# A change to a kernel

A Trainium2 kernel in raw Bass for eight cores. Each change is traced through the code before it is run; then its result is given, and at the end why.

## The inputs

From the reference program:

~~~python
D_MODEL = 2048
BATCH = 1
SEQ = 512
DEPTH = 1
D_RNN = 2048
RNN_BLOCKS = 16
RNN_BLOCK = D_RNN // RNN_BLOCKS
RNN_CONV = 4
LRU_C = 8.0
D_CONV = 2048
CONF_WIDTH = 31
MEM_LEN = 256
XA_HEADS = 4
XA_HEAD_DIM = D_MODEL // XA_HEADS
N_KEYS = 128
N_EXPERTS = N_KEYS * N_KEYS
PEER_HEADS = 8
PEER_KEY_DIM = 128
PEER_HALF = PEER_KEY_DIM // 2
PEER_TOPK = 16
PEER_HK = PEER_HEADS * PEER_TOPK
PEER_TOKEN_BLOCK = 128
DN_ALPHA = (2 * DEPTH) ** 0.25
DN_BETA = (8 * DEPTH) ** -0.25
LN_EPS = 1e-5
IN_WIDTH = 2 * D_RNN + 2 * D_CONV + 2 * D_MODEL
IN_SPLITS = (D_RNN, 2 * D_RNN, 2 * D_RNN + D_CONV, 2 * D_RNN + 2 * D_CONV, 2 * D_RNN + 2 * D_CONV + D_MODEL)
kernel_name = 'hybrid_rglru_conformer_peer_deepnorm'
~~~

The reference program's inputs, by name, type and shape, before any split over the cores:

~~~text
x: float32 [1, 512, 2048]
mem: float32 [1, 256, 2048]
w_in: float32 [1, 2048, 12288]
b_in: float32 [1, 12288]
rnn_conv_w: float32 [1, 4, 2048]
rnn_conv_b: float32 [1, 2048]
rnn_w_a: float32 [1, 16, 128, 128]
rnn_b_a: float32 [1, 2048]
rnn_w_x: float32 [1, 16, 128, 128]
rnn_b_x: float32 [1, 2048]
rnn_lambda: float32 [1, 2048]
w_rnn_out: float32 [1, 2048, 2048]
conf_dw_w: float32 [1, 31, 2048]
conf_dw_b: float32 [1, 2048]
conf_ln_g: float32 [1, 2048]
conf_ln_b: float32 [1, 2048]
w_conf_out: float32 [1, 2048, 2048]
b_conf_out: float32 [1, 2048]
w_mix_out: float32 [1, 2048, 2048]
ln1_g: float32 [1, 2048]
ln1_b: float32 [1, 2048]
xa_w_q: float32 [1, 2048, 2048]
xa_w_k: float32 [1, 2048, 2048]
xa_w_v: float32 [1, 2048, 2048]
xa_w_o: float32 [1, 2048, 2048]
ln2_g: float32 [1, 2048]
ln2_b: float32 [1, 2048]
peer_w_q: float32 [1, 2048, 1024]
peer_sub_keys: float32 [1, 2, 128, 64]
peer_u: float32 [1, 16384, 2048]
peer_v: float32 [1, 16384, 2048]
ln3_g: float32 [1, 2048]
ln3_b: float32 [1, 2048]
~~~

## The kernel

This version passes the check below. Parts that the changes do not touch are left out, as marked.

~~~python
from contextlib import ExitStack
import concourse.bass as bass
from concourse import mybir
F32 = mybir.dt.float32
F32R = mybir.dt.float32r
U32 = mybir.dt.uint32
ACT = mybir.ActivationFunctionType
ALU = mybir.AluOpType
AX_X = mybir.AxisListType.X
CORES = 8
P = 128
D = 2048
HALF = D // 2
SEQ = 512
OWN = SEQ // CORES
KC = D // P
HK = KC // 2
BANK = 512
M = 256
RNN_K, CONF_K = 4, 31
WIN = 96
HALO = WIN - OWN
HEADS, HD = 4, 512
HC = HD // P
PH, NK, TOPK, PKH = 8, 128, 16, 64
# ... lines 26 to 37 left out
IDENT, PAIRS, ONES, DIAG, STACK = range(5)
# ... lines 39 to 53 stand in the diff
class Count:
    def __init__(self, sem, known):
        self.sem, self.known, self.values = sem, known, {}
    def mark(self, name):
        assert name not in self.values, name
        self.values[name] = len(self.values) + 1
        return 1
    def at(self, name):
        return self.known[name] if self.known else 1
def mixer_order():
    names = ("cg0", "ca0"), ("cg1", "ca1"), ("gr", "grnn", "gconf", "rnn", "cfo")
# ... lines 65 to 87 stand in the diff
    top = ExitStack()
    counts = {}
    with top:
        def sb(name, shape, dt=F32, ctx=top):
            return ctx.enter_context(nc.sbuf_tensor(name, shape, dt))
        def sem(name):
            return top.enter_context(nc.semaphore(name))
# ... lines 95 to 97 left out
        psum = top.enter_context(nc.psum_tensor("psum", [P, 8, BANK], F32))
# ... lines 99 to 104 left out
        decay = sb("decay", [P, 2 * KC])
# ... lines 106 to 136 stand in the diff
        spread = sb("act_spread", [P, OWN * OWN], ctx=dctx)
        x_rows = sb("x_rows", [P, D], F32R, dctx)
# ... lines 139 to 145 stand in the diff
                ("experts", QUAD), ("exp", TOPK), ("gates", QUAD)))
        i16u, posu, place_u = ([sb(f"pick_{n}{g}", [P, w], U32, dctx) for g in range(PARTS)] for n, w in (
            ("i16u", 2 * TOPK), ("posu", TOPK), ("place_u", 2 * TOPK)))
        rows = sb("expert_rows", [P, OWN], U32, dctx)
        gates = sb("expert_gates", [P, OWN], ctx=dctx)
        total = sb("gate_total", [P, 3 * PARTS], ctx=dctx)
        iota_f = sb("iota_f", [P, TOPK], ctx=dctx)
        iota_u = sb("iota_u", [P, TOPK], U32, dctx)
# ... lines 154 to 156 left out
        t1, t2, gfm = tm
        sp = [cst[:, k * KC:(k + 1) * KC] for k in range(8)]
        *cst_sum, conf_mean, conf_sd = (cstat[:, k * OWN:(k + 1) * OWN] for k in range(4))
# ... lines 160 to 166 stand in the diff
        KEY_BANKS = (0, 1, 6, 0)
# ... lines 168 to 174 left out
        V, A, E, G = count("vector_done"), count("scalar_done"), count("tensor_done"), count("pool_done")
        tile_used = count("tile_used")
# ... lines 177 to 194 stand in the diff
        def tile(t):
            return ring[place[t]]
        def in_ring(eng, t):
# ... lines 198 to 204 stand in the diff
                k = int(name[-1])
                for n, start, w in ((OWN, 0, BANK), (HALO, BANK, M)):
                    for b in range(P // n):
                        part = src[k * HALF + b * w:k * HALF + (b + 1) * w]
                        eng.dma_start(dst[b * n:(b + 1) * n, start:start + w], part.unsqueeze(0).to_broadcast([n, w]))\
                           .then_inc(row_in[name], 16)
                return
            src = dram["rows"][ROWS.index(name)]
            for k in range(2):
                eng.dma_start(dst[k * OWN:(k + 1) * OWN, :],
                              src[k * HALF:(k + 1) * HALF].unsqueeze(0).to_broadcast([OWN, HALF]))\
                   .then_inc(row_in[name], 16)
        with nc.Block() as block:
# ... lines 218 to 254 stand in the diff
                        sp.dma_start(keys, dram["keys"]).then_inc(keys_in, 16)
                sp.wait_ge(A.sem, A.at("x2_hi"))
                sp.wait_ge(V.sem, V.at("x2_lo"))
# ... lines 258 to 261 left out
                for b in range(2):
                    sp.wait_ge(V.sem, V.at(f"ln3_x{b}"))
                    sp.dma_start(dram["out"][:, b * BANK:(b + 1) * BANK], xres[:, b * BANK:(b + 1) * BANK])\
                      .then_inc(out_sent, 16)
                sp.wait_ge(out_sent, 32)
            @block.gpsimd
            def _(pool):
                pool.memset(eps[:, :], EPS).then_inc(G.sem, G.mark("eps"))
                pool.memset(xp[:, 0:RNN_K - 1], 0.0).then_inc(G.sem, G.mark("pad"))
# ... lines 271 to 277 left out
                for g in range(2 * OWN):
                    if g < OWN and g % QUADS == 0:
                        pool.wait_ge(V.sem, V.at(f"rows{g // QUADS}"))
                    if g < SLOTS_ALL:
                        pool.wait_ge(tile_used.sem, tile_used.at(last[g]))
                    else:
                        old = g - SLOTS_ALL
                        if old < OWN:
                            pool.wait_ge(V.sem, V.at(f"dot{old}_1"))
                        else:
                            pool.wait_ge(E.sem, E.at(f"down{old - OWN}"))
                    t = g % OWN
                    pool.indirect_dma_start(ring[g % SLOTS_ALL][:, :], None, dram["peer_u" if g < OWN else "peer_v"],
                                            bass.IndirectOffsetOnAxis(ap=rows[:, t:t + 1], axis=0))\
                        .then_inc(gathered[g % SLOTS_ALL], 16)
            @block.tensor
            def _(pe):
                def square_tile(p, lhs, t, first, last, w=HALF):
# ... lines 296 to 301 left out
                    ins.then_inc(tile_used.sem, tile_used.mark(t))
                def window_tile(t):
                    in_ring(pe, t)
# ... lines 305 to 316 stand in the diff
                def transposes(name, src, p, halves_of=None):
                    for j in range(HK):
                        if halves_of and j % 4 == 0:
                            pe.wait_ge(V.sem, V.at(f"{halves_of}{j // 4}"))
# ... lines 321 to 342 stand in the diff
                    for to, start, matrix in ((win_own["cg"], 0, IDENT), (win_halo["cg"], BANK, DIAG)):
                        for j in range(to.shape[-1] // P):
                            ins = pe.matmul(to[:, j * P:(j + 1) * P], t2[:, start + j * P:start + (j + 1) * P],
                                            square[matrix], start=True, stop=True)
                    ins.then_inc(E.sem, E.mark(f"T_c{k}"))
# ... lines 348 to 351 left out
                def lru_out(k):
# ... lines 353 to 369 stand in the diff
                    if c == 12:
                        conf_stat(1)
                    for i, t in enumerate(SLOTS[c]):
# ... lines 373 to 376 left out
                        n, k = t
# ... lines 378 to 384 stand in the diff
                            square_tile(2, r1[0][:, at(k)], t, k == 0, k == KC - 1)
                        elif n == "rnn":
# ... lines 387 to 398 left out
                def norm_row(n, i, p):
                    pe.wait_ge(ln_in, 32)
                    row = 2 * (n - 1) + i
# ... lines 402 to 564 left out
                for n in range(OWN):
# ... lines 566 to 573 left out
                    for k in range(2):
                        i = 2 * n + k
                        if i >= 3:
                            pe.wait_ge(V.sem, V.at(f"dot{(i - 3) // 2}_{(i - 3) % 2}"))
# ... lines 578 to 582 left out
                        ins.then_inc(E.sem, E.mark(f"row{n}_{k}"))
# ... lines 584 to 587 left out
                for n in range(OWN):
# ... lines 589 to 591 left out
                    pe.wait_ge(gathered[g % SLOTS_ALL], 16 * (g // SLOTS_ALL + 1))
                    for b in range(2):
                        for k in range(2):
                            ins = pe.matmul(psum[k * OWN:(k + 1) * OWN, b, :], spread[:, n * OWN:(n + 1) * OWN],
                                            ring[g % SLOTS_ALL][:, k * HALF + b * BANK:k * HALF + (b + 1) * BANK],
                                            start=n == 0, stop=n == OWN - 1)
                    ins.then_inc(E.sem, E.mark(f"down{n}"))
# ... lines 599 to 604 stand in the diff
                       .then_inc(A.sem, A.mark(f"th_c{k}"))
                def window_in(k):
                    act.wait_ge(E.sem, E.at(f"T_c{k}"))
                    for i, (n, src, w) in enumerate(((OWN, win_own["cg"], BANK), (HALO, win_halo["cg"], M))):
                        to = HALO if n == OWN else 0
                        win = cwin[:, :].rearrange("p (b j h t) -> p b j h t", b=P // n, h=2, t=WIN)
# ... lines 611 to 622 stand in the diff
                        act.wait_ge(V.sem, V.at(f"own{c - 1}"))
# ... lines 624 to 635 left out
                    act.activation(sq[:, :], sq[:, :], ACT.Sqrt, scale=-1.0).then_inc(A.sem, A.mark(f"root{c}"))
# ... lines 637 to 670 stand in the diff
                    if c == 11:
                        act.wait_ge(V.sem, V.at("gconf"))
                        act.dma_start(xres[:, :], dram["x_own"]).then_inc(res_in, 16)
                        act.activation(t2[:, :], t2[:, :], ACT.Tanh, scale=0.5).then_inc(A.sem, A.mark("th_conf"))
# ... lines 675 to 682 left out
                    if c == 11:
                        act.wait_ge(V.sem, V.at("conf_center"))
                        act.activation(r1[1][:, :], r1[0][:, :], ACT.Square).then_inc(A.sem, A.mark("conf_sq"))
# ... lines 686 to 700 left out
                act.wait_ge(tile_used.sem, tile_used.at(("mix", KC - 1)))
                first_bank("x1_fm", t2, 0)
                act.wait_ge(tile_used.sem, tile_used.at(("q", KC - 1)))
# ... lines 704 to 706 left out
                def keys_out(j):
                    act.wait_ge(tile_used.sem, tile_used.at(("k", HEAD_CHUNKS[j * HC + HC - 1])))
# ... lines 709 to 724 left out
                def p_mem_in(g):
                    act.wait_ge(E.sem, E.at(f"pm{g}_0"))
                    act.activation(pm_t[:, g * D:g * D + HALF], pair(1), ACT.Copy).then_inc(A.sem, A.mark(f"pm{g}_0"))
# ... lines 728 to 740 left out
                act.wait_ge(tile_used.sem, tile_used.at(("v", HK - 1)))
# ... lines 742 to 746 left out
                act.wait_ge(tile_used.sem, tile_used.at(("xo", KC - 1)))
                first_bank("x2_fm", t2, 0)
                act.activation(x2_hi[:, :], xres[:, :], ACT.Copy).then_inc(A.sem, A.mark("x2_hi"))
# ... lines 750 to 752 left out
                act.wait_ge(tile_used.sem, tile_used.at(("pq", HK - 1)))
                act.activation(t1[:, P:BANK], psum[:, 3, P:], ACT.Copy).then_inc(A.sem, A.mark("pq_tm_others"))
                act.wait_ge(E.sem, E.at("T_pq_others"))
                act.activation(pq_fm[:, P:BANK], psum[:, 5, P:], ACT.Copy).then_inc(A.sem, A.mark("pq_fm_others"))
# ... lines 757 to 768 left out
            def _(dve):
# ... lines 770 to 782 stand in the diff
                           .then_inc(V.sem, V.mark(f"{n}{k}"))
                    dve.wait_ge(V.sem, V.at(f"ca{k}"))
                    dve.wait_ge(A.sem, A.at(f"th_c{k}"))
# ... lines 786 to 792 stand in the diff
                        dve.wait_ge(G.sem, G.at("pad"))
                    dve.scalar_tensor_tensor(xp[:, RNN_K - 1:], xr_bank, col("b_xr", c), mask[:, :],
                                             ALU.add, ALU.mult).then_inc(V.sem, V.mark(f"xp{c}"))
                def lru_conv(c):
                    for k in range(1, RNN_K):
                        if k == 1:
                            dve.wait_ge(V.sem, V.at(f"xp{c}"))
                            dve.wait_ge(A.sem, A.at(f"conv{c}_0"))
                        else:
# ... lines 802 to 807 stand in the diff
                def weights_of(name, h, k=0):
# ... lines 809 to 818 left out
                def lru_second(c, taps):
# ... lines 820 to 835 left out
                    if c < HK:
                        dve.tensor_copy(hown[:, at(c)], la[:, SEQ - OWN:]).then_inc(V.sem, V.mark(f"own{c}"))
# ... lines 838 to 842 left out
                def second_bank(name, dst, p, scale=None):
                    if scale is None:
                        ins = dve.tensor_copy(dst[:, BANK:2 * BANK], psum[:, 2 * p + 1, :])
# ... lines 846 to 851 stand in the diff
                own(dve.scalar_tensor_tensor(ab, lam, -1.0, lam, ALU.mult, ALU.max), "sp_abs")
# ... lines 853 to 868 left out
                dve.wait_ge(mask_in, 16)
# ... lines 870 to 881 stand in the diff
                        dve.tensor_tensor(t1[:, :], pair(3), xres[:, :], ALU.add).then_inc(V.sem, V.mark("grnn"))
                    if c == 11:
                        dve.wait_ge(tile_used.sem, tile_used.at(("gconf", KC - 1)))
                        dve.wait_ge(row_in["b_gconf"], 32)
                        dve.tensor_tensor(t2[:, :], pair(3), xres[:, :], ALU.add).then_inc(V.sem, V.mark("gconf"))
                        dve.tensor_reduce(cst_sum[0], r1[0][:, :].rearrange("p (s t) -> p t s", t=OWN), AX_X, ALU.add)\
                           .then_inc(V.sem, V.mark("conf_sum0"))
                    if c == 12:
                        dve.wait_ge(A.sem, A.at("conf_sq"))
                        dve.tensor_reduce(cst_sum[1], r1[1][:, :].rearrange("p (s t) -> p t s", t=OWN), AX_X, ALU.add)\
# ... lines 892 to 898 stand in the diff
                        own(dve.tensor_scalar(xres[:, :], xres[:, :], GELU_A, 1.0, ALU.mult, ALU.add), "gr_poly")
                        dve.tensor_tensor(xres[:, :], xres[:, :], gfm[:, :], ALU.mult).then_inc(V.sem, V.mark("gr_arg"))
# ... lines 901 to 907 left out
# ... lines 908 to 916 stand in the diff
# ... lines 917 to 927 left out
                dve.wait_ge(tile_used.sem, tile_used.at(("cfo", KC - 1)))
# ... lines 929 to 933 left out
                dve.wait_ge(tile_used.sem, tile_used.at(("rnn", KC - 1)))
# ... lines 935 to 937 left out
                dve.tensor_tensor(t1[:, :], t1[:, :], cwq, ALU.add).then_inc(V.sem, V.mark("merged"))
# ... lines 939 to 961 left out
                dve.wait_ge(tile_used.sem, tile_used.at(("mix", KC - 1)))
# ... lines 963 to 967 left out
                dve.wait_ge(tile_used.sem, tile_used.at(("q", KC - 1)))
# ... lines 969 to 971 left out
                def keys_out(j):
                    dve.wait_ge(tile_used.sem, tile_used.at(("k", HEAD_CHUNKS[j * HC + HC - 1])))
# ... lines 974 to 989 left out
                def p_mem_in(g):
                    dve.wait_ge(E.sem, E.at(f"pm{g}_1"))
                    dve.tensor_copy(pm_t[:, g * D + HALF:(g + 1) * D], pair(2)).then_inc(V.sem, V.mark(f"pm{g}_1"))
# ... lines 993 to 1002 left out
                dve.wait_ge(tile_used.sem, tile_used.at(("v", KC - 1)))
# ... lines 1004 to 1006 left out
                dve.wait_ge(tile_used.sem, tile_used.at(("xo", KC - 1)))
# ... lines 1008 to 1016 left out
                dve.wait_ge(tile_used.sem, tile_used.at(("pq", 1)))
                dve.tensor_copy(t1[:, 0:P], psum[:, 2, 0:P]).then_inc(V.sem, V.mark("pq_tm_first"))
                dve.wait_ge(E.sem, E.at("T_pq_first"))
                dve.tensor_copy(pq_fm[:, 0:P], psum[:, 4, 0:P]).then_inc(V.sem, V.mark("pq_fm_first"))
                def top16(name, searches):
                    for k in range(2):
                        for what in ("max", "index", "drop"):
                            if k and what == "drop":
                                continue
                            for n, (first, rest, s_out, i_out) in enumerate(searches):
# ... lines 1027 to 1034 left out
                                ins.then_inc(V.sem, V.mark(f"{name}_{what}{k}_{n}"))
                            dve.wait_ge(V.sem, V.at(f"{name}_{what}{k}_{len(searches) - 1}"))
                def pick_experts(g):
                    dve.wait_ge(E.sem, E.at(f"key_scores{g}"))
# ... lines 1039 to 1045 stand in the diff
                    sums = cand[:, g * TOPK ** 2:(g + 1) * TOPK ** 2]
# ... lines 1047 to 1076 left out
                def expert_gates(g):
# ... lines 1078 to 1081 left out
                    for k in range(2):
                        half = slice(k * OWN, (k + 1) * OWN)
                        dve.tensor_scalar(wide_g[g][half, k * TOPK:(k + 1) * TOPK], gate_e[g][half, :], inverse[half, :], 0.5,
                                          ALU.mult, ALU.mult)\
                           .then_inc(V.sem, V.mark(f"gates{g}" if k else f"gates_first{g}"))
                for g in range(PARTS - 1):
                    pick_experts(g)
                for t in range(OWN):
                    if t == EARLY_DOTS:
# ... lines 1091 to 1094 left out
                        dve.tensor_copy(gates[:, :], psum[:, 1, 0:OWN]).then_inc(V.sem, V.mark("gates_t"))
                    dve.wait_ge(gathered[t % SLOTS_ALL], 16 * (t // SLOTS_ALL + 1))
                    for k in range(2):
                        i = 2 * t + k
                        dve.wait_ge(E.sem, E.at(f"row{t}_{k}"))
                        if t:
                            dve.wait_ge(V.sem, V.at(f"dot{t - 1}_{k}"))
                        dve.scalar_tensor_tensor(junk[k][:, :], ring[t % SLOTS_ALL][:, k * HALF:(k + 1) * HALF], 1.0,
                                                 pair(1 + i % 3), ALU.mult, ALU.mult,
                                                 accum_out=dots[:, k * OWN + t:k * OWN + t + 1])\
                           .then_inc(V.sem, V.mark(f"dot{t}_{k}"))
# ... lines 1106 to 1127 left out
def kernel(**inputs):
# ... lines 1129 to 1140 left out
    def features(v):
        return np.ascontiguousarray(v.reshape(v.shape[0], -1, P).transpose(2, 1, 0))
# ... lines 1143 to 1177 left out
    for n in range(CORES):
        window = x[n * OWN:n * OWN + SEQ]
        real = (np.arange(SEQ) >= SEQ - OWN * (n + 1)).astype(np.float32)
# ... lines 1181 to 1184 left out
        consts = np.concatenate([eye, (token[:, None] == token[None]).astype(np.float32) / D,
                                 np.full((P, P), 1.0 / D, np.float32), diag, stack], axis=1)
# ... lines 1187 to 1193 stand in the diff
        dram = {n: nc.dram_tensor(f"d_{n}", v.shape, F32, kind="ExternalInput").ap() for n, v in maps[0].items()}
        dram["out"] = nc.dram_tensor("out", (P, HALF), F32, kind="ExternalOutput").ap()
        return nc, program(nc, dram, known)
    _, known = build(None)
    nc, _ = build(known)
# ... lines 1199 to 1201 left out
~~~

## The check

Each version is built for the chip and then run in the instruction-level simulator with its race detector on. The run must end, and the outputs must be finite and agree with the reference within bounds. A version can fail by a data race, a semaphore race, a deadlock, NaN or inf, wrong values, a read of memory that it has not written, or a refusal by the build. The simulator fills memory that was never written with NaN and refuses most reads of bytes that still belong to an earlier tile. The race detector takes semaphore waits and drains, with what follows from them, as order. Queue order serves between TensorE's matmuls and transposes, except in the row-tile case below; on another engine it does not order a compute instruction's write after an earlier compute instruction's read, whatever the distance. It also counts as data races, when nothing orders them, two engines on one PSUM bank and 32-partition quadrant, reads included; two matmuls from different row tiles of one tiling mode into one bank and quadrant; and two Pool instructions in which different Q7 cores both read or both write the same 16 partitions, the cores being counted from each operand's start partition. A wait on an engine's compute instruction covers its earlier compute instructions. Most reads of SBUF or PSUM bytes last written under another tensor's name are refused, padding included.

## Change 1, to the kernel above

~~~diff
--- before.py
+++ after.py
@@ -39,15 +39,17 @@
 ROWS = ("b_cg", "b_ca", "b_grnn", "b_gconf", "b_out")
 LN_ROWS = ("g1", "be1", "g2", "be2", "g3", "be3")
 NLN = len(LN_ROWS)
-SLOTS_ALL = 13
+RING, MORE = 7, 6
+SLOTS_ALL = RING + MORE
 PARTS = PHH
 QUADS = OWN // PARTS
 QUAD = P // PARTS
 GATE_PAIR = 2
 GATES = GATE_PAIR * 2 * P
+ROOM = 3200
 EARLY_DOTS = 8
 TAPS = [(h, k) for h in range(2) for k in range(CONF_K)]
-TAP_SLOTS = dict(zip(range(3, 11), (8, 8, 6, 9, 6, 8, 8, 9)))
+TAP_SLOTS = dict(zip(range(2, 11), (10, 7, 8, 4, 7, 7, 7, 7, 5)))
 def at(c):
     start = (c % HK) * P + (c // HK) * OWN
     return slice(start, start + OWN)
@@ -65,23 +67,25 @@
     window0, window1, squares = ([(n, k) for n in part for k in range(KC if part is names[2] else HK)] for part in names)
     gr, grnn, gconf, rnn, cfo = (squares[i * KC:(i + 1) * KC] for i in range(5))
     early, late = rnn[:KC - 4], rnn[KC - 4:]
-    slots = [window0[4:10], window0[10:], gr[:4] + window1[:3], window1[3:10], window1[10:] + gr[4:5], gr[5:12], gr[12:],
-             grnn[:7], grnn[7:], gconf[:HK], gconf[HK:], early[:6], early[6:11], early[11:] + cfo[:4], cfo[4:10], cfo[10:]]
-    return window0[:4], slots, late
+    slots = [window0[6:], gr[:3] + window1[:8], window1[8:], gr[3:9], gr[9:],
+             grnn[:6], grnn[6:11], grnn[11:], gconf[:6], gconf[6:11], gconf[11:], early[:6], early[6:11],
+             early[11:] + cfo[:5], cfo[5:11], cfo[11:]]
+    return window0[:6], slots, late
 FIRST, SLOTS, REST = mixer_order()
 HEAD_ORDER = (0, 2, 1, 3)
 HEAD_CHUNKS = [hd * HC + k for hd in HEAD_ORDER for k in range(HC)]
 LATER = [(n, k) for n in ("mix", "q") for k in range(KC)] + [("k", c) for c in HEAD_CHUNKS]
 LATER += [(n, k) for n in ("v", "xo", "pq") for k in range(HK if n == "pq" else KC)]
+MORE_FROM = REST[0]
 def load_order():
-    order = []
-    for q, t in enumerate(FIRST):
+    order = FIRST[:2]
+    for q, t in enumerate(FIRST[2:]):
         order += [("xw", q), t]
     order += [("xr", 0)]
     for c, tiles in enumerate(SLOTS):
         for i, t in enumerate(tiles):
             order.append(t)
-            if i == len(tiles) // 2 and c + 1 < KC:
+            if i == 1 and c + 1 < KC:
                 order.append(("xr", c + 1))
     return order + REST, LATER
 def program(nc, dram, known):
@@ -106,31 +110,38 @@
         eps = sb("eps", [P, 1])
         stat = sb("stat", [P, 8])
         soft = sb("softmax", [P, 8])
-        ring = [sb(f"ring{i}", [P, D]) for i in range(SLOTS_ALL)]
+        ring = [sb(f"ring{i}", [P, D]) for i in range(RING)]
         tm = [sb(f"work{i}", [P, HALF]) for i in range(3)]
         xres = sb("residual", [P, HALF])
         cwin = sb("conf_window", [P, KC * WIN])
         hown = sb("h_own", [P, HALF])
         actx = ExitStack()
         xc = sb("lru_conv", [P, SEQ], ctx=actx)
-        r1 = {i: sb(f"conv{i}", [P, HALF], ctx=actx) for i in range(4)}
+        r1 = {i: sb(f"conv{i}", [P, HALF], ctx=actx) for i in range(2)}
         xp = sb("lru_padded", [P, RNN_K - 1 + SEQ], ctx=actx)
         la, ix, av, tv, sq = (sb(f"lru_{n}", [P, SEQ], ctx=actx) for n in ("la", "ix", "a", "tanh", "root"))
-        gw = sb("lru_gates", [P, 2 * GATES], ctx=actx)
+        gw = sb("lru_gates", [P, GATES], ctx=actx)
+        gw_hi, gw_lo = (sb(f"lru_gates_{n}", [P, 2 * P], F32R, actx) for n in ("hi", "lo"))
+        xc_hi, xc_lo = (sb(f"lru_conv_{n}", [P, SEQ], F32R, actx) for n in ("hi", "lo"))
         mask = sb("mask", [P, SEQ], ctx=actx)
         cst = sb("softplus", [P, 8 * KC], ctx=actx)
         cstat = sb("conf_stats", [P, 4 * OWN], ctx=actx)
-        x = sb("x_window", [P, KC * SEQ], ctx=actx)
+        x96 = sb("x_window", [P, KC * WIN], ctx=actx)
+        w_hi = [sb(f"w_hi{i}", [P, HALF], F32R, actx) for i in range(2)]
+        w_lo = [sb(f"w_lo{i}", [P, HALF], F32R, actx) for i in range(2)]
+        x_hi = sb("x_hi", [P, KC * SEQ], F32R, actx)
+        x_lo = sb("x_lo", [P, KC * SEQ], F32R, actx)
         actx.close()
         bctx = ExitStack()
         mem_t = sb("mem_t", [P, KC * M], ctx=bctx)
         qk_pm = sb("qk_pm", [P, KC * M], ctx=bctx)
         probs = sb("probs", [P, 2 * M], ctx=bctx)
         p_t = sb("probs_t", [P, 2 * M], ctx=bctx)
-        sb("room", [P, HALF // 2], ctx=bctx)
-        mem = sb("mem", [P, 2 * D], ctx=bctx)
+        sb("room", [P, ROOM], ctx=bctx)
         ln_rows = sb("norm_rows", [2 * NLN, HALF], ctx=bctx)
         row_pick = sb("norm_row_pick", [2 * NLN, NLN * P], ctx=bctx)
+        mem = sb("mem", [P, 2 * D], ctx=bctx)
+        ring += [sb(f"ring{RING + i}", [P, D], ctx=bctx) for i in range(MORE)]
         bctx.close()
         qk_t, pm_t = [qk_pm[:, i * HALF:(i + 1) * HALF] for i in range(HEADS)], qk_pm
         dctx = ExitStack()
@@ -139,7 +150,6 @@
         x2_hi = sb("x2_hi", [P, HALF], F32R, dctx)
         x2_lo = sb("x2_lo", [P, HALF], F32R, dctx)
         pick = sb("pick_row", [P, OWN * QUAD], F32R, dctx)
-        st = sb("pick_scores", [P, HALF], ctx=dctx)
         s16, i16, best, places, keys_of, wide_e, gate_e, wide_g = (
             [sb(f"pick_{n}{g}", [P, w], ctx=dctx) for g in range(PARTS)] for n, w in (
                 ("s16", 2 * TOPK), ("i16", 2 * TOPK), ("best", TOPK), ("place", 2 * TOPK), ("keys", 2 * TOPK),
@@ -160,7 +170,7 @@
         cwq, keys = cwin[:, 0:HALF], cwin[:, HALF:HALF + 2 * NK]
         qk_tm = [t1, hown]
         cand, eq, junk = cwq, hown, [t1, t2]
-        pq_fm = gfm
+        pq_fm, st = gfm[:, 0:BANK], gfm[:, BANK:]
         win_own = {"cg": psum[:, 4, :], "ca": psum[:, 5, :]}
         win_halo = {"cg": psum[:, 1, 0:M], "ca": psum[:, 1, M:2 * M]}
         xr_bank = psum[:, 0, :]
@@ -177,18 +187,23 @@
         loaded = [sem(f"ring_loaded{i}") for i in range(SLOTS_ALL)]
         vec_in, const_in, mask_in, ln_in, out_sent = (
             sem(n) for n in ("vec_in", "const_in", "mask_in", "norm_rows_in", "out_sent"))
-        x_in = [sem(f"x_in{q}") for q in range(4)]
-        gw_in = [sem(f"gates_in{i}") for i in range(2)]
+        gw_in = sem("gates_in")
+        x96_in = sem("x_window_in")
+        xr_half = sem("lru_input_half")
+        x_hi_made, x_lo_made = sem("x_hi_made"), sem("x_lo_made")
+        w_hi_made, w_lo_made = sem("w_hi_made"), sem("w_lo_made")
         row_in = {n: sem(f"in_{n}") for n in ("b_cg0", "b_cg1", "b_ca0", "b_ca1") + ROWS[2:]}
         row_names = ROWS[:2]
         res_in, mem_in, keys_in, rows_moved = sem("res_in"), sem("mem_in"), sem("keys_in"), sem("x_rows_in")
         order_a, order_b = load_order()
         place, last, nth = {}, {}, {}
         before = {}
+        turn = list(range(RING))
         for t in order_a + order_b:
-            if t[0] == "xw":
-                continue
-            i = len(place) % SLOTS_ALL
+            if t == MORE_FROM:
+                turn = list(range(RING, SLOTS_ALL)) + turn
+            i = turn.pop(0)
+            turn.append(i)
             place[t], before[t] = i, last.get(i)
             nth[t] = nth[last[i]] + 1 if i in last else 1
             last[i] = t
@@ -198,7 +213,7 @@
             eng.wait_ge(loaded[place[t]], 16 * nth[t])
         gathered = [sem(f"gathered{i}") for i in range(SLOTS_ALL)]
         def xown(k):
-            return x[:, (k + 1) * SEQ - OWN:(k + 1) * SEQ]
+            return x96[:, (k + 1) * WIN - OWN:(k + 1) * WIN]
         def load_row(eng, name, dst):
             if name[:-1] in row_names:
                 src = dram["rows"][ROWS.index(name[:-1])]
@@ -218,37 +233,41 @@
             @block.sync
             def _(sp):
                 def load(t):
-                    if t[0] == "xw":
-                        sp.dma_start(x[:, t[1] * D:(t[1] + 1) * D], dram["xw"][t[1]]).then_inc(x_in[t[1]], 16)
-                        return
-                    if before[t] is not None:
-                        sp.wait_ge(tile_used.sem, tile_used.at(before[t]))
+                    old = before[t]
+                    if old is None:
+                        if place[t] >= RING:
+                            sp.wait_ge(xr_half, 2 * KC)
+                    elif old[0] == "xw":
+                        sp.wait_ge(x_lo_made, old[1] + 1)
+                    elif old[0] == "xr":
+                        sp.wait_ge(w_lo_made, 2 * old[1] + 2)
+                    else:
+                        sp.wait_ge(tile_used.sem, tile_used.at(old))
                     n = dram[t[0]].shape[-1]
                     sp.dma_start(tile(t)[:, 0:n], dram[t[0]][t[1]]).then_inc(loaded[place[t]], 16)
                 def load_gates(c):
-                    i = c // GATE_PAIR
-                    if i > 1:
-                        sp.wait_ge(E.sem, E.at(f"gates{c - GATE_PAIR - 1}"))
-                    sp.dma_start(gw[:, (i % 2) * GATES:(i % 2 + 1) * GATES], dram["gates_w"][i]).then_inc(gw_in[i % 2], 16)
+                    if c:
+                        sp.wait_ge(V.sem, V.at(f"gw_lo{c - 1}"))
+                    sp.dma_start(gw[:, :], dram["gates_w"][c // GATE_PAIR]).then_inc(gw_in, 16)
+                sp.dma_start(x96[:, :], dram["x96"]).then_inc(x96_in, 16)
                 for t in order_a:
-                    if t[0] == "xr" and t[1] % GATE_PAIR == 1 and t[1] > GATE_PAIR + 1:
-                        load_gates(t[1] - 1)
                     load(t)
+                    if t == ("cg0", 1):
+                        load_row(sp, "b_cg0", xres)
+                        load_row(sp, "b_ca0", gfm)
                     if t == ("xr", 0):
                         sp.dma_start(vec[:, :], dram["vecs"]).then_inc(vec_in, 16)
                         sp.dma_start(mask[:, :], dram["mask"].to_broadcast([P, SEQ])).then_inc(mask_in, 16)
                         sp.dma_start(consts[:, :], dram["consts"]).then_inc(const_in, 16)
                         load_gates(0)
-                        load_gates(GATE_PAIR)
+                    if t[0] == "xr" and t[1] and t[1] % GATE_PAIR == 0:
+                        load_gates(t[1])
                     if t == ("rnn", KC - 1):
-                        sp.wait_ge(tile_used.sem, tile_used.at(("xr", KC - 1)))
+                        sp.wait_ge(xr_half, 2 * KC)
                         sp.dma_start(mem[:, :].rearrange("p (m n) -> p m n", m=2),
                                      dram["mem"].rearrange("(m p) n -> p m n", p=P)).then_inc(mem_in, 16)
                         sp.dma_start(ln_rows[:, :], dram["ln_rows"]).then_inc(ln_in, 16)
                         sp.dma_start(row_pick[:, :], dram["ln_row_pick"]).then_inc(ln_in, 16)
-                    if t == ("ca0", 0):
-                        load_row(sp, "b_cg0", r1[2])
-                        load_row(sp, "b_ca0", r1[3])
                 for t in order_b:
                     load(t)
                     if t == ("pq", 0):
@@ -305,12 +324,14 @@
                     for r in range(2):
                         k = 2 * t[1] + r
                         for b in range(2):
-                            pe.matmul(win_own[t[0][:2]][b * OWN:(b + 1) * OWN, :], xown(k),
-                                      tile(t)[:, r * HALF + b * BANK:r * HALF + (b + 1) * BANK],
-                                      start=k == 0, stop=k == KC - 1)
+                            for g in range(OWN // HALO):
+                                to, own = b * OWN + g * HALO, x96[:, k * WIN + (1 + g) * HALO:k * WIN + (2 + g) * HALO]
+                                pe.matmul(win_own[t[0][:2]][to:to + HALO, :], own,
+                                          tile(t)[:, r * HALF + b * BANK:r * HALF + (b + 1) * BANK],
+                                          start=k == 0, stop=k == KC - 1, tile_position=(0, to))
                         for b in range(P // HALO):
                             ins = pe.matmul(win_halo[t[0][:2]][b * HALO:(b + 1) * HALO, :],
-                                            x[:, (k + 1) * SEQ - WIN:(k + 1) * SEQ - OWN],
+                                            x96[:, k * WIN:k * WIN + HALO],
                                             tile(t)[:, r * HALF + b * M:r * HALF + (b + 1) * M],
                                             start=k == 0, stop=k == KC - 1, tile_position=(0, b * HALO))
                     ins.then_inc(tile_used.sem, tile_used.mark(t))
@@ -321,22 +342,29 @@
                         ins = pe.transpose(psum[:, 2 * p + j // 4, (j % 4) * P:(j % 4 + 1) * P],
                                            src[:, j * P:(j + 1) * P], square[IDENT])
                     ins.then_inc(E.sem, E.mark(f"T_{name}"))
-                def xr(c):
-                    in_ring(pe, ("xr", c))
+                def xr(c, s):
+                    pe.wait_ge(x_lo_made, 2 * s + 2)
                     if c:
                         pe.wait_ge(V.sem, V.at(f"xp{c - 1}"))
-                    for k in range(KC):
-                        ins = pe.matmul(xr_bank, tile(("xr", c))[:, k * P:(k + 1) * P], x[:, k * SEQ:(k + 1) * SEQ],
-                                        start=k == 0, stop=k == KC - 1)
-                    ins.then_inc(tile_used.sem, tile_used.mark(("xr", c)))
+                    pe.wait_ge(w_lo_made, 2 * c + s + 1)
+                    for k in range(HK):
+                        kk = s * HK + k
+                        wh, wl = w_hi[s][:, k * P:(k + 1) * P], w_lo[s][:, k * P:(k + 1) * P]
+                        xh, xl = x_hi[:, kk * SEQ:(kk + 1) * SEQ], x_lo[:, kk * SEQ:(kk + 1) * SEQ]
+                        pe.matmul(xr_bank, wh, xh, start=kk == 0, stop=False)
+                        pe.matmul(xr_bank, wh, xl, start=False, stop=False)
+                        ins = pe.matmul(xr_bank, wl, xh, start=False, stop=kk == KC - 1)
+                    ins.then_inc(xr_half, 1)
                 def lru_gates(c):
-                    pe.wait_ge(gw_in[c // GATE_PAIR % 2], 16 * (c // GATE_PAIR // 2 + 1))
-                    pe.wait_ge(V.sem, V.at(f"conv{c}_{RNN_K - 1}"))
+                    pe.wait_ge(V.sem, V.at(f"gw_lo{c}"))
+                    pe.wait_ge(V.sem, V.at(f"xc_lo{c}"))
                     if c:
                         pe.wait_ge(A.sem, A.at(f"thi{c - 1}"))
                     for j in range(2):
-                        start = (c % (2 * GATE_PAIR)) * 2 * P + j * P
-                        ins = pe.matmul(psum[:, 2 + j, :], gw[:, start:start + P], xc[:, :], start=True, stop=True)
+                        wh, wl = gw_hi[:, j * P:(j + 1) * P], gw_lo[:, j * P:(j + 1) * P]
+                        pe.matmul(psum[:, 2 + j, :], wh, xc_hi[:, :], start=True, stop=False)
+                        pe.matmul(psum[:, 2 + j, :], wh, xc_lo[:, :], start=False, stop=False)
+                        ins = pe.matmul(psum[:, 2 + j, :], wl, xc_hi[:, :], start=False, stop=True)
                     ins.then_inc(E.sem, E.mark(f"gates{c}"))
                 def window_transposes(k):
                     pe.wait_ge(V.sem, V.at(f"c{k}"))
@@ -353,17 +381,15 @@
                     pe.wait_ge(V.sem, V.at("gconf"))
                     pe.wait_ge(V.sem, V.at("r_first" if k < HK else f"own{k}"))
                     square_tile(3, hown[:, at(k)], ("rnn", k), k == 0, k == KC - 1)
-                for q, t in enumerate(FIRST):
-                    pe.wait_ge(x_in[q], 16)
+                pe.wait_ge(x96_in, 16)
+                for t in FIRST:
                     window_tile(t)
                 for c in range(KC):
-                    xr(c)
-                    if c == 2:
-                        pe.wait_ge(const_in, 16)
-                        window_transposes(0)
+                    xr(c, 0)
+                    xr(c, 1)
+                    if c == 3:
+                        window_transposes(1)
                     if c == 5:
-                        window_transposes(1)
-                    if c == 7:
                         pe.wait_ge(A.sem, A.at("gr_tm"))
                         pe.wait_ge(V.sem, V.at("gr_tm"))
                         transposes("gr", xres, 3)
@@ -378,7 +404,10 @@
                         if n in ("cg0", "ca0", "ca1"):
                             window_tile(t)
                         elif n == "cg1":
-                            pe.wait_ge(A.sem, A.at("cwin0_1"))
+                            if k == 0:
+                                pe.wait_ge(const_in, 16)
+                                window_transposes(0)
+                                pe.wait_ge(A.sem, A.at("cwin0_1"))
                             window_tile(t)
                         elif n == "cfo":
                             pe.wait_ge(V.sem, V.at("conf_out"))
@@ -599,6 +628,12 @@
                 norm(3, 2)
             @block.scalar
             def _(act):
+                def w_his(c, s):
+                    in_ring(act, ("xr", c))
+                    if c:
+                        act.wait_ge(xr_half, 2 * c + s - 1)
+                    act.activation(w_hi[s][:, :], tile(("xr", c))[:, s * HALF:(s + 1) * HALF], ACT.Copy)\
+                       .then_inc(w_hi_made, 1)
                 def window_tanh(k):
                     act.wait_ge(V.sem, V.at(f"cg{k}"))
                     act.activation(t1[:, 0:BANK + M], t1[:, 0:BANK + M], ACT.Tanh, scale=0.5)\
@@ -611,12 +646,20 @@
                         act.activation(win[:, :, :, k, to:to + n],
                                        src.rearrange("p (j b t) -> p b j t", b=P // n, t=n),
                                        ACT.Copy, scale=0.5).then_inc(A.sem, A.mark(f"cwin{k}_{i}"))
+                def gates_hi(c):
+                    act.wait_ge(gw_in, 16 * (c // GATE_PAIR + 1))
+                    if c:
+                        act.wait_ge(E.sem, E.at(f"gates{c - 1}"))
+                    start = c % GATE_PAIR * 2 * P
+                    act.activation(gw_hi[:, :], gw[:, start:start + 2 * P], ACT.Copy).then_inc(A.sem, A.mark(f"gw_hi{c}"))
                 def lru_first(c):
                     act.wait_ge(V.sem, V.at(f"xp{c}"))
                     if c:
                         act.wait_ge(V.sem, V.at(f"ix{c - 1}"))
                     act.activation(xc[:, :], xp[:, 0:SEQ], ACT.Identity, scale=col("rnn_w", c),
                                    bias=col("rnn_b", c)).then_inc(A.sem, A.mark(f"conv{c}_0"))
+                    act.wait_ge(V.sem, V.at(f"conv{c}_3"))
+                    act.activation(xc_hi[:, :], xc[:, :], ACT.Copy).then_inc(A.sem, A.mark(f"xc_hi{c}"))
                 def lru_second(c):
                     act.wait_ge(E.sem, E.at(f"gates{c}"))
                     if c:
@@ -637,34 +680,43 @@
                 def first_bank(name, dst, p, scale=1.0):
                     act.activation(dst[:, 0:BANK], psum[:, 2 * p, :], ACT.Copy, scale=scale)\
                        .then_inc(A.sem, A.mark(name))
+                for q in range(4):
+                    in_ring(act, ("xw", q))
+                    act.activation(x_hi[:, q * D:(q + 1) * D], tile(("xw", q))[:, :], ACT.Copy).then_inc(x_hi_made, 1)
+                for s in range(2):
+                    w_his(0, s)
                 act.wait_ge(V.sem, V.at("sp_abs"))
                 act.activation(sp[0], sp[1], ACT.Exp, scale=-1.0).then_inc(A.sem, A.mark("sp_exp"))
                 act.wait_ge(V.sem, V.at("sp_w"))
                 act.activation(sp[3], sp[2], ACT.Ln).then_inc(A.sem, A.mark("sp_ln"))
                 act.wait_ge(vec_in, 16)
                 for c in range(KC):
-                    if c in (2, 5):
-                        window_tanh(c // 5)
-                    if c == 7:
+                    gates_hi(c)
+                    if c in (1, 3):
+                        window_tanh(c // 2)
+                    if c == 5:
                         act.wait_ge(tile_used.sem, tile_used.at(("gr", KC - 1)))
                         first_bank("gr_tm", xres, 3)
-                    if c == 8:
+                    if c == 6:
                         act.wait_ge(V.sem, V.at("gelu"))
                         load_row(act, "b_grnn", xres)
                     if c == 11:
                         act.wait_ge(V.sem, V.at(f"conv_add1_{CONF_K - 1}"))
                         load_row(act, "b_out", cwq)
                     lru_first(c)
-                    if c in (2, 5):
-                        window_in(c // 5)
-                    if c == 2:
+                    if c in (1, 3):
+                        window_in(c // 2)
+                    if c == 1:
                         act.wait_ge(V.sem, V.at("ca0"))
-                        load_row(act, "b_cg1", r1[2])
-                        load_row(act, "b_ca1", r1[3])
-                    if c == 7:
+                        load_row(act, "b_cg1", xres)
+                        load_row(act, "b_ca1", gfm)
+                    if c + 1 < KC:
+                        w_his(c + 1, 0)
+                        w_his(c + 1, 1)
+                    if c == 5:
                         act.wait_ge(V.sem, V.at("gr_arg"))
                         act.activation(xres[:, :], xres[:, :], ACT.Tanh, scale=GELU_C).then_inc(A.sem, A.mark("gr_tanh"))
-                    if c == 9:
+                    if c == 8:
                         act.wait_ge(V.sem, V.at("grnn"))
                         load_row(act, "b_gconf", xres)
                         act.activation(t1[:, :], t1[:, :], ACT.Tanh, scale=0.5).then_inc(A.sem, A.mark("th_rnn"))
@@ -770,13 +822,17 @@
                 def own(ins, name):
                     ins.then_inc(V.sem, V.mark(name))
                     dve.wait_ge(V.sem, V.at(name))
+                def w_los(c, s):
+                    dve.wait_ge(w_hi_made, 2 * c + s + 1)
+                    dve.tensor_tensor(w_lo[s][:, :], tile(("xr", c))[:, s * HALF:(s + 1) * HALF],
+                                      w_hi[s][:, :].bitcast(F32), ALU.subtract).then_inc(w_lo_made, 1)
                 def window_gate(k):
                     for n in ("b_cg", "b_ca"):
                         dve.wait_ge(row_in[f"{n}{k}"], 16 * (P // OWN + P // HALO))
                     if k:
                         dve.wait_ge(E.sem, E.at("T_c0"))
                     dve.wait_ge(tile_used.sem, tile_used.at((f"ca{k}", HK - 1)))
-                    for n, to, row in (("cg", t1, r1[2]), ("ca", t2, r1[3])):
+                    for n, to, row in (("cg", t1, xres), ("ca", t2, gfm)):
                         dve.tensor_tensor(to[:, 0:BANK], win_own[n], row[:, 0:BANK], ALU.add)\
                            .then_inc(V.sem, V.mark(f"{n}{k}_own"))
                         dve.tensor_tensor(to[:, BANK:BANK + M], win_halo[n], row[:, BANK:BANK + M], ALU.add)\
@@ -786,7 +842,7 @@
                     dve.scalar_tensor_tensor(t2[:, 0:BANK + M], t1[:, 0:BANK + M], 1.0, t2[:, 0:BANK + M], ALU.add, ALU.mult)\
                        .then_inc(V.sem, V.mark(f"c{k}"))
                 def lru_first(c):
-                    dve.wait_ge(tile_used.sem, tile_used.at(("xr", c)))
+                    dve.wait_ge(xr_half, 2 * c + 2)
                     if c:
                         dve.wait_ge(V.sem, V.at(f"conv{c - 1}_3"))
                     else:
@@ -802,6 +858,13 @@
                             dve.wait_ge(V.sem, V.at(f"conv{c}_{k - 1}"))
                         dve.scalar_tensor_tensor(xc[:, :], xp[:, k:k + SEQ], col("rnn_w", k * KC + c), xc[:, :],
                                                  ALU.mult, ALU.add).then_inc(V.sem, V.mark(f"conv{c}_{k}"))
+                    start = c % GATE_PAIR * 2 * P
+                    dve.wait_ge(A.sem, A.at(f"gw_hi{c}"))
+                    dve.tensor_tensor(gw_lo[:, :], gw[:, start:start + 2 * P], gw_hi[:, :].bitcast(F32), ALU.subtract)\
+                       .then_inc(V.sem, V.mark(f"gw_lo{c}"))
+                    dve.wait_ge(A.sem, A.at(f"xc_hi{c}"))
+                    dve.tensor_tensor(xc_lo[:, :], xc[:, :], xc_hi[:, :].bitcast(F32), ALU.subtract)\
+                       .then_inc(V.sem, V.mark(f"xc_lo{c}"))
                 win = cwin[:, :].rearrange("p (s t) -> p s t", t=WIN)
                 def by_half(v, h):
                     return v.rearrange("p (j h t) -> p j h t", h=2, t=OWN)[:, :, h, :]
@@ -846,6 +909,12 @@
                     else:
                         ins = dve.tensor_scalar(dst[:, BANK:2 * BANK], psum[:, 2 * p + 1, :], scale, None, ALU.mult)
                     ins.then_inc(V.sem, V.mark(name))
+                for q in range(4):
+                    dve.wait_ge(x_hi_made, q + 1)
+                    dve.tensor_tensor(x_lo[:, q * D:(q + 1) * D], tile(("xw", q))[:, :],
+                                      x_hi[:, q * D:(q + 1) * D].bitcast(F32), ALU.subtract).then_inc(x_lo_made, 1)
+                for s in range(2):
+                    w_los(0, s)
                 dve.wait_ge(vec_in, 16)
                 lam = vec[:, COLS["lam"]:COLS["lam"] + KC]
                 e, ab, w, lw, a1, a2, a3, a4 = sp
@@ -870,12 +939,12 @@
                 taps = list(TAPS)
                 for c in range(KC):
                     mine, taps = taps[:TAP_SLOTS.get(c, 0)], taps[TAP_SLOTS.get(c, 0):]
-                    if c in (2, 5):
-                        window_gate(c // 5)
-                    if c == 7:
+                    if c in (1, 3):
+                        window_gate(c // 2)
+                    if c == 5:
                         dve.wait_ge(tile_used.sem, tile_used.at(("gr", KC - 1)))
                         second_bank("gr_tm", xres, 3)
-                    if c == 9:
+                    if c == 8:
                         dve.wait_ge(tile_used.sem, tile_used.at(("grnn", KC - 1)))
                         dve.wait_ge(row_in["b_grnn"], 32)
                         dve.wait_ge(E.sem, E.at("T_c1"))
@@ -892,7 +961,10 @@
                            .then_inc(V.sem, V.mark("conf_sum1"))
                     lru_first(c)
                     lru_conv(c)
-                    if c == 7:
+                    if c + 1 < KC:
+                        w_los(c + 1, 0)
+                        w_los(c + 1, 1)
+                    if c == 5:
                         dve.wait_ge(E.sem, E.at("T_gr"))
                         own(dve.tensor_tensor(by_slot(gfm[:, :]), by_slot(pair(3)), slots_of("b_gr"), ALU.add), "gr_bias")
                         own(dve.tensor_tensor(xres[:, :], gfm[:, :], gfm[:, :], ALU.mult), "gr_sq")
@@ -908,9 +980,10 @@
                     for t in mine[:-3]:
                         tap(*t)
                     lru_second(c, mine[-3:])
-                    if c == 7:
+                    if c == 5:
                         dve.wait_ge(A.sem, A.at("gr_tanh"))
                         own(dve.scalar_tensor_tensor(gfm[:, :], xres[:, :], 1.0, gfm[:, :], ALU.add, ALU.mult), "gelu")
+                    if c == HK - 1:
                         done, gelu = (v[:, :].rearrange("p (j h t) -> p j h t", h=2, t=OWN)[:, :, 0, :]
                                       for v in (hown, gfm))
                         dve.wait_ge(V.sem, V.at(f"own{HK - 1}"))
@@ -1039,7 +1112,7 @@
                     own16, place16 = s16[g], i16u[g]
                     first, second = (own16[:, k * TOPK:(k + 1) * TOPK] for k in range(2))
                     top16(f"keys{g}", [(psum[:, KEY_BANKS[g], k * NK:(k + 1) * NK],
-                                        st[:, (2 * g + k) * NK:(2 * g + k + 1) * NK],
+                                        st[:, (2 * (g % 2) + k) * NK:(2 * (g % 2) + k + 1) * NK],
                                         own16[:, k * TOPK:(k + 1) * TOPK], place16[:, k * TOPK:(k + 1) * TOPK])
                                        for k in range(2)])
                     dve.tensor_copy(i16[g][:, :], place16[:, :]).then_inc(V.sem, V.mark(f"i16_{g}"))
@@ -1187,7 +1260,7 @@
         pieces = features(window).reshape(P, 4, D).transpose(1, 0, 2)
         own = window[-OWN:].reshape(OWN, 2, HALF).transpose(1, 0, 2).reshape(P, HALF)
         maps.append({**shared, "xw": np.ascontiguousarray(pieces),
-                     "mask": real[None],
+                     "x96": features(window[-WIN:]).reshape(P, KC * WIN), "mask": real[None],
                      "x_own": np.ascontiguousarray(own), "consts": consts})
     def build(known):
         nc = bacc.Bacc("TRN2", target_bir_lowering=False, num_devices=CORES)
~~~

### Trace

1. Hunks in order.
 - Constants: 7 resident `ring` slots plus 6 late ones, `ROOM`, new `TAP_SLOTS`.
 - `mixer_order`/`load_order`: new slots; `xw` pieces and `xr` pass through the ring.
 - SBUF: `r1` 4→2, `gw` halved; new `gw_hi/lo`, `xc_hi/lo`, `x96`, `w_hi/lo`, `x_hi/lo`; `mem` and six rings overlaid in `bctx`.
 - `st` becomes `gfm[:, BANK:]`.
 - Semaphores `gw_in`, `x96_in`, `xr_half`, `x_*_made`, `w_*_made`; `turn` placement.
 - SP: new reuse waits, gate loads, bias rows in `xres`/`gfm`.
 - PE: 32-partition window tiles; three-product `xr` and gates; transposes at slot 1 and c=3.
 - ACT/DVE: splits, events moved to c=1,3,5,6,8. Host: `x96`.

2. Slots. The parts are 10, 11, 8, 6, 7, 6, 5, 5, 6, 5, 5, 6, 5, 6, 6, 5: sixteen entries, and each tile occurs once. The taps sum to 10+7+8+4+7+7+7+7+5 = 62 = 2·31, ending at c=10, before `conf_sum0` at c=11. `gr` ends in slot 4 (read at c=5), `grnn` in slot 7 (read at c=8), `gconf` in slot 10 (read at c=11), `ca0` in 0 (gate at c=1), `ca1` in 2 (gate at c=3).

3. First ring trips: cg0-0→0, cg0-1→1, xw0→2, cg0-2→3, xw1→4, cg0-3→5, xw2→6, cg0-4→0, xw3→1, cg0-5→2 (`x_lo_made` 1), xr0→3, cg0-6→4 (`x_lo_made` 2), cg0-7→5, xr1→6 (3), ca0-0→0, ca0-1→1 (4), ca0-3→3 (`w_lo_made` 2), ca0-6→6 (`w_lo_made` 4). Does PE hang at ca0-6? It needs `w_los(1,1)`, which DVE issues after `lru_conv(0)`; that needs `xr(0,*)`, the gate load and ACT's splits, none needing ca0-6. No cycle.

4. Slot 1: gr0→1, gr1→2, xr2→3, gr2→4, cg1-0→5, cg1-5→3 behind `w_lo_made` 6. ACT's `w_his(2)` follows `window_in(0)`, which waits `T_c0`. PE issues that transpose at cg1-0, before cg1-5, and `c0` needs ca0-7, the bias rows and ACT's tanh at the top of c=1. The chain is acyclic.

5. Middle and last: xr7's slot held xr6, released by `w_los(6)` in DVE's c=5; xr6's held gr11, used in slot 4; xr8's held grnn7 in slot 6; xr15's held xr14, released in c=13. So the new ACT/DVE waits for `xr(c+1)` rest only on earlier slots. PE's grnn0 may wait for `gr_bias` (deciding line left out); that follows `w_los(6)`, satisfied the same way.

6. Gates. `load_gates(c)` waits `gw_lo{c-1}`, while ACT waits `gw_in >= 16 * (c // GATE_PAIR + 1)`. For c=2, `gw_lo1` came after `gw_hi1`, which waited 16; so only one load is in flight and each wait has one set of increments. The SP stall needs gates0 and xr1, both already loaded. For c=14 it needs `gw_lo13`, with slot 12 loaded. `gw_hi` is rewritten after `gates{c-1}`. `xc_hi` follows on the same ACT stream, and DVE's lows follow ACT's marks. `xc` is rewritten after `ix{c-1}`, which covers DVE's `xc_lo` read; ACT's own read of `xc` is followed by `conv{c}_0` only after DVE events that waited `xc_hi`.

7. Weight halves. `w_his(c+1,s)` waits `xr_half` at 2c+1+s: exactly `xr(c,s)` done. PE had waited `w_lo_made`, so DVE's read of `w_hi[s]` is over too. DVE writes `w_lo[s]` after `w_hi_made`, inheriting that order. DVE reads the ring tile after ACT's `in_ring`, and the reload waits 2c+2 lows.

8. Window operands. `x96` holds 96 columns per k: halo 0..31, own 32..95. `(1+g)*HALO` gives 32 and 64; `xown(k)` gives k·96+32..95. Outputs start at 0, 32, 64, 96 with matching column position and row tile 0: separate quadrants. In bank 1 the ca halo's `start` clears cg's bits, but cg has finished by then; only bits are cleared, per the Trainium skill's PSUM page. Could cg1-0 overwrite bank 4 or 1 while ACT reads? `pe.wait_ge(A.sem, A.at("cwin0_1"))` stands before it. `window_transposes(1)` waits `c1`.

9. Bias rows. Row 0 lands in the unused `xres`/`gfm`; ACT reloads after V `ca0`, marked after all four adds. At c=5 both banks into `xres` follow window gate 1 through V waits; DVE writes `gfm` itself. `b_grnn` waits `gelu`, `b_gconf` waits `grnn`. `gelu` at c=5 survives in `gfm` until c=7.

10. Overlay, in words. `actx`, widths summed: xc 512, r1→2560, xp→3075, five→5635, gw→6147, gw hi/lo→6659, xc hi/lo→7683, mask→8195, cst→8323, cstat→8579, x96→10115, w_hi→12163, w_lo→14211, x_hi→22403, x_lo→30595. `bctx`: 9216+3200 = 12416, norm_rows→13440, row_pick→14208, mem→18304, rings→30592. The early DMAs cover only w_lo, x_hi, x_lo, all dead at `xr_half` 32, and both `load` for place ≥ 7 and the mem load wait for that. rnn12..15 take 7..10, and PE finishes slot 15 without them, so SP's stall ends.

11. `mem_t` (0..4096) now lies on `xp`, `la` and `ix`, formerly only on xc and r1. Its writers are in left-out lines. The mem DMA is queued after rnn15, and rnn15's matmul waits `own15`; a transpose queued after it would be ordered. Their exact place is not visible.

12. `dctx` sums to about 11.6K words if PARTS is 4, plus left-out lines, under norm_rows at 12416. `st` index (2·(g%2)+k) reaches 3, so 512 columns fit `gfm[:, BANK:]`; the printed pq copies stay in 0:512. Reuse at g=2 follows the waits closing `top16`.

13. Space. Rings save 12288 words and `actx` grows 12800: 512 words, 2 KiB, more. Constants and vectors are partly unseen, so the total cannot be formed; a rough guess leaves under 1 KiB of slack.

14. Types. Highs and lows are written as F32R by ACT copy and DVE subtract, like `x2_hi`/`x2_lo`; both operands of each product are F32R. DVE reads highs through `bitcast(F32)` and all inputs use full partitions. hi·hi + hi·lo + lo·hi keeps the product accurate, and one `start` opens each group.

15. Weighing. No certain fault appears. The residual risks are the unseen space sum and the overlay of `mem_t` on `la`. The riskiest new access is the late ring loads over `x_hi`/`x_lo`, closed by `sp.wait_ge(xr_half, 2 * KC)`. The forecast is that the version should pass.

Verdict before the run: it passes the check (chance of passing: 75 in 100).

### Result

The version passed the check.

## Why change 1 passed

A near version failed with a data race:

~~~text
RaceCondition: Single-core race (core 0)
READ(norm_rows) without proper synchronization with prior op WRITE(iota_u) which is Pool instruction #17, but this READ is only synchronized with Pool instructions through #6.
Prior Instruction I-547 :  PL Iota out=[dt.uint32@iota_u_set:[[16, 128], [1, 16]]] pattern=[[1, 16]] base=0 channel_multiplier=0  update:S[pool_done]++1
Current Instruction I-3816 :  PE Matmult wait:S[norm_rows_in]>=32 out=[dt.float32@psum_set:[[4096, 128], [1, 512]]] in=[dt.float32@norm_rows_set:[[1024, 12], [1, 512]], dt.float32@norm_row_pick_set+256:[[768, 12], [1, 128]]] start_tensor_calc=True stop_tensor_calc=True tile_size=(32, 128) tile_position=(0, 0) 
~~~

From that version to this one:

~~~diff
--- before.py
+++ after.py
@@ -151,5 +151,4 @@
         x2_lo = sb("x2_lo", [P, HALF], F32R, dctx)
         pick = sb("pick_row", [P, OWN * QUAD], F32R, dctx)
-        st = sb("pick_scores", [P, HALF], ctx=dctx)
         s16, i16, best, places, keys_of, wide_e, gate_e, wide_g = (
             [sb(f"pick_{n}{g}", [P, w], ctx=dctx) for g in range(PARTS)] for n, w in (
@@ -172,5 +171,5 @@
         qk_tm = [t1, hown]
         cand, eq, junk = cwq, hown, [t1, t2]
-        pq_fm = gfm
+        pq_fm, st = gfm[:, 0:BANK], gfm[:, BANK:]
         win_own = {"cg": psum[:, 4, :], "ca": psum[:, 5, :]}
         win_halo = {"cg": psum[:, 1, 0:M], "ca": psum[:, 1, M:2 * M]}
@@ -1114,5 +1113,5 @@
                     first, second = (own16[:, k * TOPK:(k + 1) * TOPK] for k in range(2))
                     top16(f"keys{g}", [(psum[:, KEY_BANKS[g], k * NK:(k + 1) * NK],
-                                        st[:, (2 * g + k) * NK:(2 * g + k + 1) * NK],
+                                        st[:, (2 * (g % 2) + k) * NK:(2 * (g % 2) + k + 1) * NK],
                                         own16[:, k * TOPK:(k + 1) * TOPK], place16[:, k * TOPK:(k + 1) * TOPK])
                                        for k in range(2)])
~~~

The case rests on address arithmetic. `ROOM = 3200` starts `norm_rows` at word 9216 + 3200 = 12416, and it ends at 13440. Those rows must outlive the `dctx` scratch laid over the same start, because `norm_row` still reads them for norm 3 after the experts are picked.

With `PARTS` = 4 (likely, from the four `KEY_BANKS`), the printed `dctx` tensors end at `iota_u`, words 11616 to 11632. That is 784 words short of the rows, with left-out lines behind them.

The near version kept `st = sb("pick_scores", [P, HALF], ctx=dctx)`. Its 1024 words move `iota_u` to 12640 to 12656. The message names exactly this pair: Pool's Iota writes `iota_u`, and a TensorE matmul reads the first 512 columns of `norm_rows`, words 12416 to 12928, synchronized with Pool only through #6.

Here `st` is `gfm[:, BANK:]`, which holds 512 words. The index `2 * (g % 2) + k` reaches 3 and so ends at 512. The printed `pq_fm` copies use `gfm` columns 0 to 512, and the same DVE stream reuses the scores at g = 2 after `top16` waits on its last mark.

The rule comes from the message and the check: when two engines access shared bytes and one of them writes, semaphore waits or drains, with what follows from them, must order the two, whatever the tensors' names.

The trace in hindsight. Step 12 decided it: about 11.6K words under 12416 (recount 11632), and `st` fitting 512 columns. The slot walk (xr7 over xr6, xr8 over grnn7), the semaphore counts, the `actx` widths summing to 30595 and the net 512 words all recount.

Step 15 ranked the late ring loads as riskiest, while the near run broke at the boundary of step 12. Step 12 rested on four `PARTS` and left-out lines, step 11 on unseen `mem_t` writers, step 13 on a guessed slack, and step 5 on a left-out wait. The pass settles these for the checker: the space fits and no unordered pair was reported. The numeric margin and the chip are not run.

To carry over. When a change moves a long-lived buffer under another overlay of the same memory, sum that overlay's tensors in words up to the buffer's new start, and check that scratch moved elsewhere fits its new width and index range.
